# A change to a kernel

A Trainium2 kernel in raw Bass. Each change is traced through the code before it is run; then its result is given, and at the end why.

## The inputs

From the reference program:

~~~python
D_MODEL = 1024
BATCH = 1
SEQ = 128
DEPTH = 2
DEC_BATCH = 1
DEC_SEQ = 256
PAST_LEN = 128
GRID_W = 64
N_EVEN = (DEPTH + 1) // 2
N_ODD = DEPTH // 2
NORM_EPS = 1e-6
ROPE_BASE = 10000.0
HA = 4
DKA = 128
DVA = 128
GLA_CHUNK = 16
HB = 4
DKB = 128
DVB = 128
MLSTM_CHUNK = 64
HQ_C = 8
HKV_C = 2
G_C = HQ_C // HKV_C
HD_C = 64
WINDOW = 128
BAND_BLOCK = 128
H_D = 8
D_CQ = 384
D_C = 256
NOPE = 64
ROPE = 32
VD = 64
Q_BLOCK = 128
D_FF = -(-8 * D_MODEL // (3 * 256)) * 256
MIX_EVEN = HA * DVA + HB * DVB
MIX_ODD = HQ_C * HD_C + H_D * VD
EVEN_SPLITS = (HA * DKA, HA * DKA, HA * DKA, HA * DVA, HA * DVA, HB * DKB, HB * DKB, HB * DVB, HB * DVB, 4 * HB)
ODD_SPLITS = (HQ_C * HD_C, HKV_C * HD_C, HKV_C * HD_C, D_CQ, D_C, ROPE)
P_EVEN = sum(EVEN_SPLITS)
P_ODD = sum(ODD_SPLITS)
F32 = jnp.float32
kernel_name = 'hybrid_diffusion_prefix_trunk_step'
~~~

The reference program's inputs, by name, type and shape:

~~~text
x_prompt: float32 [1, 128, 1024]
x_sample: float32 [1, 256, 1024]
state_hgrn: float32 [1, 1, 2, 4, 128, 128]
state_mlstm_c: float32 [1, 1, 2, 4, 128, 128]
state_mlstm_n: float32 [1, 1, 2, 4, 128]
state_mlstm_m: float32 [1, 1, 2, 4]
cache_swa_k: float32 [1, 1, 128, 2, 64]
cache_swa_v: float32 [1, 1, 128, 2, 64]
cache_mla_ckv: float32 [1, 1, 128, 256]
cache_mla_krope: float32 [1, 1, 128, 32]
c: float32 [1, 1024]
c_ctx: float32 [1024]
w_in_even: float32 [1, 1024, 4624]
hgrn_lower_bounds: float32 [2, 2, 512]
hgrn_norm_g: float32 [1, 128]
mlstm_gate_bias: float32 [1, 4, 4]
mlstm_norm_g: float32 [1, 128]
w_out_even: float32 [1, 1024, 1024]
w_in_odd: float32 [1, 1024, 1440]
swa_sink: float32 [1, 8]
mla_q_norm_g: float32 [1, 384]
mla_w_uq: float32 [1, 384, 768]
mla_kv_norm_g: float32 [1, 256]
mla_w_uk: float32 [1, 256, 512]
mla_w_uv: float32 [1, 256, 512]
w_out_odd: float32 [1, 1024, 1024]
ada_w: float32 [2, 1024, 6144]
ada_b: float32 [2, 6144]
norm1_g: float32 [2, 1024]
norm2_g: float32 [2, 1024]
ffn_w1: float32 [2, 1024, 2816]
ffn_w3: float32 [2, 1024, 2816]
ffn_w2: float32 [2, 2816, 1024]
final_norm_g: float32 [1024]
~~~

## The kernel

This version passes the check below. Parts that the changes do not touch are left out, as marked.

~~~python
from contextlib import ExitStack
import numpy as np
import concourse.bass as bass
from concourse import mybir
F32 = mybir.dt.float32
F32R = mybir.dt.float32r
I32 = mybir.dt.int32
ALU = mybir.AluOpType
ACT = mybir.ActivationFunctionType
AX = mybir.AxisListType
P = 128
D = 1024
DT = D // P
TC = 128
TL = 256
T = TC + TL
NCH = T // P
H = 4
FF = 2816
FT = FF // P
WE = 4624
WO = 1440
EPS = 1e-6
HS = 8
TK = T + P
BIG = 1e30
TURN_LAG, VALUE_LAG = 3, 4
PR = TURN_LAG + 1
LEVELS = [0, 1, 2, 4, 8, 16, 32, 64]
ROWS = {}
# ... lines 31 to 36 left out
NROWS = _n
CONSTS = {}
# ... lines 39 to 43 left out
NCONST = _n
# ... lines 45 to 48 left out
NALL = _n
def shape_constants():
    out = np.zeros((P, NALL), np.float32)
    def put(name, value):
        a, k = CONSTS[name]
        out[:value.shape[0], a:a + k] = value.reshape(value.shape[0], k)
    put("ident", np.eye(P, dtype=np.float32))
    put("ones", np.ones((P, P), np.float32))
    put("strips", np.tile(np.eye(32, 2, dtype=np.float32), (4, 1)))
    pos = np.arange(TL)
    rows, cols = (pos // 64).astype(np.float32), (pos % 64).astype(np.float32)
    for name, d, n in (("swa", 64, 2), ("mla", 32, 4)):
# ... lines 61 to 73 left out
        put(name + "_cos", np.tile(cos, (n, 1)))
        put(name + "_sin", np.tile(sin, (n, 1)))
# ... lines 76 to 86 left out
    rep[96:] = np.tile(np.eye(32, dtype=np.float32), (1, 4))
    put("rep", rep)
    return out
ADA_PLACES = {"start": 4, "norm0": 1, "hgrn_norm": 1, "mlstm": 4, "mlstm_norm": 1, "norm1": 1, "ffn0": 10,
              "norm2": 1, "norm3": 1}
assert sum(ADA_PLACES.values()) == 24
VADA, VADA_UP = 2 * ADA_PLACES["ffn0"], 12
VADA_AT_UP = {3 + 3 * n // 2: n for n in range(VADA_UP)}
VADA_AT_DOWN = {n: VADA_UP + n for n in range(VADA - VADA_UP)}
def ada_pairs(place):
    at = 0
    for name, n in ADA_PLACES.items():
        if name == place:
            return range(at, at + n)
        at += n
    raise KeyError(place)
def plan_units():
    units = []
    add = lambda name, n, kt, cols, first=0: units.extend((name, first + i, kt, cols) for i in range(n))
    def ada(place):
        units.extend((f"ada{p // 12}", 2 * (p % 12) + i, DT, 256) for p in ada_pairs(place) for i in range(2))
# ... lines 108 to 134 left out
def build(nc, I, O):
    units = plan_units()
    RAW, SPLIT = 3, 2
# ... lines 138 to 143 left out
    with ctx:
        def sb(name, shape, dt=F32):
            return ctx.enter_context(nc.sbuf_tensor(name, shape, dt))
        def sem(name):
            return ctx.enter_context(nc.semaphore(name))
        X = sb("X", [P, DT, T])
# ... lines 150 to 156 left out
        ada_b_col = sb("ada_b_col", [P, 96])
        cond = sb("cond", [P, DT, 32])
        ada_row = sb("ada_row", [P, 2, 512])
        mod = sb("mod", [P, 2, 48, 2])
# ... lines 161 to 174 left out
        def overlay(tensors):
            with ExitStack() as phase:
                return [phase.enter_context(nc.sbuf_tensor(n, s, dt)) for n, s, dt in tensors]
        xtok, vec_rows, ada_rows = overlay([
            ("xtok", [P, NCH, D], F32), ("vec_rows", [P, P], F32), ("ada_rows", [96, P], F32)])
        HB = [P, H, T]
# ... lines 181 to 187 left out
            ("ckvf", [P, 2, T], F32), ("cq_hi", [P, 3, T], F32R), ("cq_lo", [P, 3, T], F32R),
            ("ckv_hi", [P, 2, TK], F32R), ("ckv_lo", [P, 2, TK], F32R), ("kr4", [P, TK], F32),
            ("qn", [P, 4, T], F32), ("qr", [P, 2, T], F32), ("kn", [P, 4, TK], F32), ("vm", [P, 4, 512], F32),
            ("krr", [P, T], F32), ("rt", [P, 2, TL], F32), ("pr", [P, PR, 512], F32), ("pT", [P, 2, 512], F32),
            ("cin_k", [P, P], F32), ("cin_c", [P, 256], F32), ("cin_r", [P, 4, 32], F32),
            ("out_k", [P, P], F32), ("out_c", [P, 256], F32), ("out_r", [P, 32], F32), ("st", [P, PR, 5, 4], F32)])
        u_hi, u_lo, sa, uf, vada_sum, vada_raw = overlay([
            ("u_hi", [P, FT, T], F32R), ("u_lo", [P, FT, T], F32R), ("sa", [P, 2, T], F32), ("uf", [P, 2, T], F32),
            ("vada_sum", [P, 4, 2, 256], F32), ("vada_raw", [P, 2, 2048], F32)])
        def cst(name):
            a, k = CONSTS[name]
            return const[:, a:a + k] if a < NCONST else const_odd[:, a - NCONST:a - NCONST + k]
        ident, ones = cst("ident"), cst("ones")
        flat = lambda t: t[:].rearrange("p a b -> p (a b)")
        kt4 = [flat(kf)[:, 0:512], flat(kf)[:, 512:1024], flat(kf)[:, 1024:1536], flat(q)[:, 1024:1536]]
# ... lines 203 to 212 left out
        G = gates[:, 0:48].rearrange("p (c j) -> p c j", c=NCH)
        LF = gates[:, 64:88].rearrange("p (c d h) -> p c d h", c=NCH, d=2)
        LE = gates[:, 96:120].rearrange("p (c d h) -> p c d h", c=NCH, d=2)
        GB = gates[:, 128:176].rearrange("p (c k h) -> p c k h", c=NCH, k=4)
        m_out = gates[0:4, 176:178]
        n_out = flat(SI)[0:1, 512:1536].rearrange("p (d h k) -> p d h k", d=2, h=H)
        QK = flat(kf)[:, 0:1280].rearrange("p (b n) -> p b n", b=2)
# ... lines 220 to 227 left out
        bank = [ctx.enter_context(nc.psum_tensor(f"bank{i}", [P, 512], F32)) for i in range(8)]
        class Ring:
            def __init__(self, name, banks):
                self.name, self.banks, self.n, self.at = name, banks, len(banks), {}
                self.done = sem(name + "_filled")
                self.free = [sem(f"{name}{b}_read") for b in banks]
            def fill(self, pe, key):
                m = self.at[key] = len(self.at)
                if m >= self.n:
                    pe.wait_ge(self.free[m % self.n], m // self.n)
                return bank[self.banks[m % self.n]]
            def filled(self, eng, key):
                eng.wait_ge(self.done, self.at[key] + 1)
                return bank[self.banks[self.at[key] % self.n]]
            def read(self, key):
                return self.free[self.at[key] % self.n]
            def was_read(self, eng, key):
                eng.wait_ge(self.read(key), self.at[key] // self.n + 1)
        dense = Ring("dense", [0, 1, 2])
        adas = Ring("ada", [3, 4])
        misc = Ring("misc", [5, 6, 7])
        pvs = Ring("pv", [4])
        S = {}
        def signal(*names):
            for n in names:
                S[n] = sem(n)
        signal("raw_in0", "raw_in1", "raw_in2", "hi_ready", "lo_ready", "half_used")
        signal("cond_clear", "const_in", "c_in", "rest_in", "rows_in", "adab_in", "small_in", "m0_in", "x_in", "state_in", "c0_in", "cache_in", "odd_in")
        signal("bounds_exp", "vada_part", "vada_ready")
        signal("sq_ready", "rstd_ready", "ht_ready", "hhi_ready", "h_ready")
        signal("uhi_ready", "u_ready")
        signal("pe_own", "dve_own", "act_own")
        signal("bounds_ready", "level_ready", "kfin_ready", "qi_ready",
               "s_out")
        signal("gates_log", "gates_ready", "gates_abs", "rows_m", "rows_done", "A_ready", "k_in_ready", "h_done", "m_sent", "c_sent")
# ... lines 263 to 273 left out
        vada_in = [sem("vada_in0"), sem("vada_in1")]
        raw_in = [S["raw_in0"], S["raw_in1"], S["raw_in2"]]
        first_vada = ada_pairs("ffn0")[0]
# ... lines 277 to 279 left out
        def mix_part(h, tile):
            kind, part, j = tile
            base = 0 if kind == "swa" else 4
            return h[:, base + 2 * j:base + 2 * j + 2, 0:P] if part == "ctx" else h[:, base + j, P:T]
        def mix_bank(bk, tile):
            return bk[:, 0:2 * P].rearrange("p (j t) -> p j t", j=2) if tile[1] == "ctx" else bk[:, 0:2 * P]
        marks = {}
        def mark(mm, key):
            marks[key] = len(marks) + 1
            mm.then_inc(S["half_used"], 1)
# ... lines 290 to 298 left out
                        job_tile.append((kind, "lat", j))
        ends = [(n == 0 or job_tile[n - 1] != job_tile[n], n == len(jobs) - 1 or job_tile[n + 1] != job_tile[n])
                for n in range(len(jobs))]
        def pv_at(n, h):
            kind, heads, t, _, _ = jobs[n]
            return (h - heads[0]) // 2 * P if t == 0 else (t - 1) * P
        vada_at_up = {3 * q + 6: q for q in range(VADA_UP // 2)}
        vada_at_down = {min(2 * q + 2, DT - 1): VADA_UP // 2 + q for q in range((VADA - VADA_UP) // 2)}
        starts = []
        for n, (kind, heads, t, _, _) in enumerate(jobs):
            starts.append({(i, 0) for i in range(2)} if t == 0 else ({(0, 0)} if t == 1 else set()))
        @block.tensor
        def _(pe):
            def raw_unit(u):
                pe.wait_ge(raw_in[u % RAW], raw_need[u])
                return raw[u % RAW][:, 0:2048].rearrange("p (k n) -> p k n", k=DT)
            def weight(u, kt, k, c, n=P):
                at = units[u][3] * k + c
                return w_hi[split_index[u] % SPLIT][:, at:at + n], w_lo[split_index[u] % SPLIT][:, at:at + n]
            def three(out, terms, first=True, last=True):
                for j, (s_hi, s_lo, m_hi, m_lo) in enumerate(terms):
                    pe.matmul(out, s_hi, m_hi, start=first and j == 0, stop=False)
                    pe.matmul(out, s_hi, m_lo, start=False, stop=False)
                    mm = pe.matmul(out, s_lo, m_hi, start=False, stop=last and j == len(terms) - 1)
                return mm
            def unit_ready(u):
                pe.wait_ge(S["lo_ready"], split_index[u] + 1)
            def features(key, u, c, k_tiles=DT, x=(h_hi, h_lo), n=T):
                out = dense.fill(pe, key)[:, 0:n]
                unit_ready(u)
                three(out, [(*weight(u, k_tiles, k, c), x[0][:, k, 0:n], x[1][:, k, 0:n]) for k in range(k_tiles)])\
                    .then_inc(dense.done, 1)
                release[u] = (dense.done, dense.at[key] + 1)
            def first_features(keys, u, ready):
                outs = [dense.fill(pe, key)[:, 0:T] for key in keys]
                unit_ready(u)
                for k in range(DT):
                    pe.wait_ge(S["h_ready"], ready + k + 1)
                    for i, out in enumerate(outs):
                        mm = three(out, [(*weight(u, DT, k, i * P), h_hi[:, k, :], h_lo[:, k, :])], k == 0, k == DT - 1)
                        if k == DT - 1:
                            mm.then_inc(dense.done, 1)
                release[u] = (dense.done, dense.at[keys[1]] + 1)
            def tokens(key, u, c, n, chunk, k_tiles=DT, x=(h_hi, h_lo), out=None, more=False, last=True):
                bk = dense.fill(pe, key) if out is None else out[0]
                at = 0 if out is None else out[1]
# ... lines 345 to 358 left out
            def turn(ring, key, parts):
                bk = ring.fill(pe, key)
                for at, src in parts:
                    rows, cols = src.shape
                    tr = pe.transpose(bk[0:cols, at:at + rows], src, const[0:rows, 0:rows])
                tr.then_inc(ring.done, 1)
            def vada_columns(q):
                out = adas.fill(pe, ("vada", q))
                pe.wait_ge(S["vada_ready"], 2 * q + 2)
                for j in range(4):
                    for c in range(2):
                        part = vada_sum[:, (2 * q + j // 2) % 4, c, j % 2 * P:j % 2 * P + P]
                        mm = pe.matmul(out[:, 2 * j + c:2 * j + c + 1], part, ones[:, 0:1],
                                       start=j == 0 and c == 0, stop=True, skip_group_check=True)
                mm.then_inc(adas.done, 1)
            def strips(out, i, w):
                for k in range(DT):
                    g = k % 4
                    mm = pe.matmul(out[32 * g:32 * g + 32, 256 * i:256 * i + 256], cond[:, k, :], w[:, k, :],
                                   start=i == 0 and k < 4, stop=k >= 4, skip_group_check=True)
                return mm
            columns_made = [0]
            def columns_to(end):
                while columns_made[0] < end:
                    p = columns_made[0]
                    out = adas.fill(pe, ("mod", p))
                    adas.was_read(pe, ("ada", p))
                    for j in range(4):
                        mm = pe.matmul(out[:, 2 * j:2 * j + 2], ada_row[:, p % 2, j * P:j * P + P], cst("strips"),
                                       start=j == 0, stop=True, skip_group_check=True)
                    mm.then_inc(adas.done, 1)
                    columns_made[0] += 1
            def modulation(place, pairs=None, between=None):
                for p in (ada_pairs(place) if pairs is None else pairs):
                    out = adas.fill(pe, ("ada", p))
                    for i in range(2):
                        u = number[(f"ada{p // 12}", 2 * (p % 12) + i)]
                        mm = strips(out, i, raw_unit(u))
                        if i == 0:
                            mark(mm, ("ada", p))
                            release[u] = (S["half_used"], marks[("ada", p)])
                            if between is not None:
                                between()
                                between = None
                    mm.then_inc(adas.done, 1)
                    release[u] = (adas.done, adas.at[("ada", p)] + 1)
                    columns_to(p)
            def stat(n):
                out = misc.fill(pe, ("stat", n))
                for i in range(2):
                    pe.wait_ge(S["sq_ready"], 2 * n + i + 1)
                    mm = pe.matmul(out[:, 0:T], ones, sq[:, i, :], start=i == 0, stop=i == 1)
                mm.then_inc(misc.done, 1)
            def out_projection(l, ready):
                first_features([("out", l, m) for m in range(2)], number[(f"out{l}", 0)], ready)
                for m in range(2, DT):
                    features(("out", l, m), number[(f"out{l}", m // 2)], m % 2 * P)
            def ffn(l, ready):
                first_features([("gate", l, 0), ("up", l, 0)], number[(f"up{l}", 0)], ready)
                for f in range(1, FT):
                    u = number[(f"up{l}", f)]
                    features(("gate", l, f), u, 0)
                    features(("up", l, f), u, P)
                    if f == 1:
                        columns_to(first_vada if l == 0 else 24)
                    if l == 0 and f in vada_at_up:
                        vada_columns(vada_at_up[f])
                for m in range(DT):
                    out = dense.fill(pe, ("down", l, m))[:, 0:T]
                    for half in range(2):
                        u = number[(f"down{l}", 2 * m + half)]
                        unit_ready(u)
                        for k in range(11):
                            f = 11 * half + k
                            if m == 0:
                                pe.wait_ge(S["u_ready"], FT * l + f + 1)
                            mm = three(out, [(*weight(u, 11, k, 0), u_hi[:, f, :], u_lo[:, f, :])],
                                       f == 0, f == FT - 1)
                        if half == 0:
                            mark(mm, ("half", l, m))
                            release[u] = (S["half_used"], marks[("half", l, m)])
                    mm.then_inc(dense.done, 1)
                    release[u] = (dense.done, dense.at[("down", l, m)] + 1)
                    if l == 0 and m in vada_at_down:
                        vada_columns(vada_at_down[m])
            pe.wait_ge(S["const_in"], 16)
            pe.wait_ge(S["c_in"], 32)
            turn(misc, "cond", [(0, vec_rows[0:2 * DT, :])])
            misc.was_read(pe, "cond")
            modulation("start", range(0, 1))
            pe.wait_ge(S["x_in"], 32)
# ... lines 450 to 458 left out
            out = misc.fill(pe, "rowb")
            pe.matmul(out[:, 0:32], ones[0:1, :], row_in[:, :], start=True, stop=True).then_inc(misc.done, 1)
            modulation("start", range(1, 3))
            stat(0)
# ... lines 463 to 469 left out
            def level(i):
                pe.wait_ge(S["level_ready"], i + 1)
                for c in range(NCH):
                    out = misc.fill(pe, ("level", i, c))
                    for h in range(H):
                        mm = pe.matmul(out[:, h * P:(h + 1) * P], Kd[:, h, c * P:(c + 1) * P],
                                       Qd[:, h, c * P:(c + 1) * P], start=h == 0, stop=h == H - 1,
                                       skip_group_check=True)
                    mm.then_inc(misc.done, 1)
# ... lines 479 to 554 left out
            def mix_norm(kind, n0, place, squares):
                pairs = ada_pairs(place)
                for h in range(H):
                    modulation(place, pairs[h:h + 1])
                    pe.wait_ge(S["mo_sq"], n0 + h + 1)
                    out = misc.fill(pe, (kind, h))
                    pe.matmul(out[:, 0:T], ones, squares[:, h, :], start=True, stop=True).then_inc(misc.done, 1)
            mix_norm("hg_norm", 0, "hgrn_norm", hg_sq)
            def qk(h):
                bk = dense.fill(pe, ("qk", h))
                blocks = [(0, 0), (1, 1), (1, 2), (2, 2)]
                for i, (s, t) in enumerate(blocks):
                    mm = pe.matmul(bk[:, i * P:(i + 1) * P], km[:, h, s * P:(s + 1) * P], qm[:, h, t * P:(t + 1) * P],
                                   start=i == 0, stop=i == 3, skip_group_check=True)
                mm.then_inc(dense.done, 1)
                bk = dense.fill(pe, ("qk10", h))
                pe.matmul(bk[:, 0:P], km[:, h, 2 * P:3 * P], qm[:, h, P:2 * P], start=True, stop=True)\
                    .then_inc(dense.done, 1)
            def decays(j):
# ... lines 574 to 577 left out
                M = row_M[:, d, :]
# ... lines 579 to 587 left out
            def sums(j):
# ... lines 589 to 619 left out
                pe.matmul(bk[0:1, P:2 * P], Ew[:, j % 2, at:at + 1], k_tok[:, h * P:(h + 1) * P],
                          start=False, stop=True, skip_group_check=True).then_inc(misc.done, 1)
            qk(0)
            pe.wait_ge(S["rows_done"], 2)
# ... lines 624 to 630 left out
                sums(j)
                modulation("mlstm", ada_pairs("mlstm")[j:j + 1])
            mix_norm("ml_norm", 4, "mlstm_norm", ml_sq)
            out_projection(0, 8)
            modulation("norm1", between=lambda: stat(1))
            ffn(0, 16)
            columns_made[0] = first_vada + VADA // 2
            modulation("norm2", between=lambda: stat(2))
            in1 = lambda i: number[("in1", i)]
            first_features([("qc", 0), ("qc", 1)], in1(0), 24)
            for j in range(2, 4):
                features(("qc", j), in1(1), j % 2 * P)
            features(("kc",), in1(2), 0)
# ... lines 644 to 648 left out
            def rotate(key, matrix, src):
                out = misc.fill(pe, key)
                pe.matmul(out[:, 0:TL], matrix, src, start=True, stop=True).then_inc(misc.done, 1)
# ... lines 652 to 656 left out
            def norm_of(key, k_tiles, n0):
                out = misc.fill(pe, key)
                for k in range(k_tiles):
                    pe.wait_ge(S["cq_sq"], n0 + k + 1)
                    mm = pe.matmul(out[:, 0:T], ones, sq[:, k % 2, :], start=k == 0, stop=k == k_tiles - 1)
                    if k < k_tiles - 1:
                        mark(mm, (key, k))
                mm.then_inc(misc.done, 1)
# ... lines 665 to 734 left out
            def turned(n, job):
                kind, heads, t, k0, nk = job
                pe.wait_ge(S["p_ready"], n + 1)
                w = len(heads) * nk
                turn(misc, ("pT", n), [(i * P, pr[:, n % PR, i * P:(i + 1) * P]) for i in range(w // P)])
# ... lines 740 to 826 left out
        def _(pool):
            for s, u in enumerate(split_units):
                n = units[u][2] * units[u][3]
                pool.wait_ge(S["hi_ready"], s + 1)
                pool.tensor_tensor(w_lo[s % SPLIT][:, 0:n], raw[u % RAW][:, 0:n],
                                   w_hi[s % SPLIT][:, 0:n].bitcast(F32), ALU.subtract).then_inc(S["lo_ready"], 1)
        @block.scalar
        def _(act):
            own = [0]
            split_at = [0]
            def step(ins):
                own[0] += 1
                ins.then_inc(S["act_own"], 1)
                act.wait_ge(S["act_own"], own[0])
            def split_to(end):
                while split_at[0] < min(end, len(split_units)):
                    s = split_at[0]
                    u = split_units[s]
                    n = units[u][2] * units[u][3]
                    act.wait_ge(raw_in[u % RAW], raw_need[u])
                    if s >= SPLIT:
                        act.wait_ge(*release[split_units[s - SPLIT]])
                    act.activation(w_hi[s % SPLIT][:, 0:n], raw[u % RAW][:, 0:n], ACT.Copy)\
                        .then_inc(S["hi_ready"], 1)
                    split_at[0] += 1
            def ahead(name, i, last=None):
                s = split_index[number[(name, i)]]
                split_to(min(s + SPLIT, last if last is not None else s + SPLIT))
            def end_of(name, n):
                return split_index[number[(name, n - 1)]] + 1
            def evacuate(ring, key, dst, src, func=ACT.Copy, **kw):
                bk = ring.filled(act, key)
                act.activation(dst, src(bk), func, **kw).then_inc(ring.read(key), 1)
            def square(src, i):
                act.activation(sq[:, i % 2, :], src, ACT.Square).then_inc(S["cq_sq"], 1)
            def norm(n, base):
                act.activation(table_col[:, :], eps_col[:, :], ACT.Ln)
                bk = misc.filled(act, ("stat", n))
                act.activation(rstd[:, 0, :], bk[:, 0:T], ACT.Ln, bias=eps_col[:, :], scale=1.0 / D)\
                    .then_inc(misc.read(("stat", n)), 1)
                misc.was_read(act, ("stat", n))
                act.activation(rstd[:, 0, :], rstd[:, 0, :], ACT.Exp, scale=-0.5).then_inc(S["rstd_ready"], 1)
                if n == 0:
                    split_to(SPLIT)
                if n < 4:
                    l, k = n // 2, 3 * (n % 2)
                    for m in range(DT):
                        act.wait_ge(S["ht_ready"], base + m + 1)
                        for c, a, b in ((1, 0, TC), (0, TC, T)):
                            ins = act.activation(h_hi[:, m, a:b], ht[:, m % 2, a:b], ACT.Identity,
                                                 bias=mod[:, l, 8 * k + m, c:c + 1])
                        ins.then_inc(S["hhi_ready"], 1)
            def out_projection(l, n):
                for m in range(DT):
                    ahead(f"out{l}", m // 2, end_of(f"up{l}", FT))
                split_to(split_index[number[(f"up{l}", 0)]] + SPLIT)
            def fetch_vada(step_key):
                if step_key in fetch_at:
                    n = fetch_at[step_key]
                    if n >= 2:
                        act.wait_ge(S["vada_ready"], n - 1)
                    p = first_vada + n // 2
                    at = 256 * (2 * (p % 12) + n % 2)
                    act.dma_start(vada_raw[:, n % 2, :].rearrange("p (k n) -> p k n", k=DT),
                                  I["ada_w"][p // 12].rearrange("(k p) n -> p k n", p=P)[:, :, at:at + 256])\
                        .then_inc(vada_in[n % 2], 16)
            def ffn(l, n):
                end = end_of(f"up{l}", FT)
                for f in range(FT):
                    ahead(f"up{l}", f)
                    if l == 0:
                        fetch_vada(("up", f))
                    bk = dense.filled(act, ("gate", l, f))
                    if f >= 2:
                        dense.was_read(act, ("up", l, f - 2))
                    act.activation(sa[:, f % 2, :], bk[:, 0:T], ACT.Silu).then_inc(dense.read(("gate", l, f)), 1)
                    dense.was_read(act, ("up", l, f))
                    act.activation(u_hi[:, f, :], uf[:, f % 2, :], ACT.Copy).then_inc(S["uhi_ready"], 1)
                for m in range(DT):
                    if l == 0:
                        fetch_vada(("down", m))
                    split_to(split_index[number[(f"down{l}", 2 * m + 1)]] + SPLIT)
                split_to(end_of(f"down{l}", 16) + SPLIT)
            def load_rows(name):
                at, k = ROWS[name]
                a = I[name]
                src = {1: lambda: a.rearrange("(r e) -> r e", e=P),
                       2: lambda: a.rearrange("n (r e) -> (n r) e", e=P),
                       3: lambda: a.rearrange("n d (r e) -> (n d r) e", e=P),
                       5: lambda: a.rearrange("b n d h e -> (b n d h) e")}[len(a.shape)]()
                act.dma_start(vec_rows[at:at + k, :], src)\
                    .then_inc(S["c_in" if name in ("c", "c_ctx") else "rows_in"], 16)
# ... lines 919 to 922 left out
            act.activation(cond[:, :, 0:2], bk[:, 0:2 * DT].rearrange("p (c k) -> p k c", c=2), ACT.Silu)\
                .then_inc(misc.read("cond"), 1)
            for name in list(ROWS)[2:]:
                load_rows(name)
# ... lines 927 to 935 left out
            act.wait_ge(S["bounds_ready"], 1)
            act.activation(bound_exp[:, 0:2, :], bound_exp[:, 0:2, :], ACT.Exp).then_inc(S["bounds_exp"], 1)
            split_to(1)
            norm(0, 0)
# ... lines 940 to 987 left out
            def head_rms(kind, src, squares):
                for h in range(H):
                    act.activation(squares[:, h, :], src[:, h, :], ACT.Square).then_inc(S["mo_sq"], 1)
                for h in range(H):
                    bk = misc.filled(act, (kind, h))
                    act.activation(squares[:, h, :], bk[:, 0:T], ACT.Ln, bias=eps_col[:, :], scale=1.0 / P)\
                        .then_inc(misc.read((kind, h)), 1)
                for h in range(H):
                    misc.was_read(act, (kind, h))
                    act.activation(squares[:, h, :], squares[:, h, :], ACT.Exp, scale=-0.5)\
                        .then_inc(S["mo_rstd"], 1)
            def head_high(h, base):
                act.wait_ge(S["ht_ready"], base + h + 1)
                act.activation(h_hi[:, base - 8 + h, :], ht[:, h % 2, :], ACT.Copy).then_inc(S["hhi_ready"], 1)
# ... lines 1002 to 1011 left out
            def take_qk(h):
                if h >= 2:
                    act.wait_ge(S["A_ready"], 2 * (h - 1))
                evacuate(dense, ("qk", h), QK[:, h % 2, 0:512], lambda b: b[:, :])
                evacuate(dense, ("qk10", h), QK[:, h % 2, 512:640], lambda b: b[:, 0:P])
            def decays(j):
                h, d = j // 2, j % 2
                bk = dense.filled(act, ("M", j))
                if j >= 2:
                    act.wait_ge(S["k_in_ready"], j - 1)
                    misc.filled(act, ("C", j - 2))
                cuts = (0, P, T, 512) if d == 0 else (0, P, 2 * P, 512)
                for c in range(NCH):
                    e = act.activation(Ew[:, j % 2, cuts[c]:cuts[c + 1]], bk[:, cuts[c]:cuts[c + 1]], ACT.Exp,
                                       scale=-1.0, bias=GB[:, c, d, h:h + 1])
                e.then_inc(dense.read(("M", j)), 1)
# ... lines 1028 to 1055 left out
            act.wait_ge(S["c_sent"], 32)
            ffn(0, 2)
            cache = [(cin_k[:], I["cache_swa_k"].rearrange("b n t h e -> (b n t) (h e)")),
                     (vt[:, 3, :], I["cache_swa_v"].rearrange("b n t h e -> (b n t) (h e)")),
                     (cin_c[:], I["cache_mla_ckv"].rearrange("b n t e -> (b n t) e"))]
            cache += [(cin_r[:, i, :], I["cache_mla_krope"].rearrange("b n t e -> (b n t) e")) for i in range(4)]
            adas.filled(act, ("vada", VADA // 2 - 1))
            act.dma_start(const_odd[:, :], I["shape_constants"][:, NCONST:NALL]).then_inc(S["odd_in"], 16)
            for dst, src in cache:
                act.dma_start(dst, src).then_inc(S["cache_in"], 16)
            norm(2, 24)
            end = end_of("uv", 2)
            for j in range(4):
# ... lines 1069 to 1174 left out
        def _(dve):
# ... lines 1176 to 1178 left out
            def step(ins):
                own[0] += 1
                ins.then_inc(S["dve_own"], 1)
                dve.wait_ge(S["dve_own"], own[0])
            biases_made = [0]
            def biases_to(end):
                while biases_made[0] < end:
                    p = biases_made[0]
                    l, t = p // 12, 4 * (p % 12)
                    bk = adas.filled(dve, ("mod", p))
                    dve.tensor_tensor(mod[:, l, t:t + 4, :], bk[:, 0:8].rearrange("p (j c) -> p j c", c=2),
                                      ada_b_col[:, 48 * l + t:48 * l + t + 4].unsqueeze(2).to_broadcast([P, 4, 2]),
                                      ALU.add).then_inc(adas.read(("mod", p)), 1)
                    adas.was_read(dve, ("mod", p))
                    biases_made[0] += 1
            def modulation(place, pairs=None):
                for p in (ada_pairs(place) if pairs is None else pairs):
                    bk = adas.filled(dve, ("ada", p))
                    if ("mod", p - 2) in adas.at:
                        adas.filled(dve, ("mod", p - 2))
                    dve.tensor_copy(ada_row[:, p % 2, :], bk[:, :]).then_inc(adas.read(("ada", p)), 1)
                    biases_to(p)
            def gains(n):
                l, k = n // 2, 1 + 3 * (n % 2)
                step(dve.tensor_scalar(gain[:, n], mod[:, l, 8 * k:8 * k + 8, :], 1.0, None, ALU.add))
                g = vec[:, ROWS[f"norm{n % 2 + 1}_g"][0] + 8 * l:][:, 0:8]
                step(dve.tensor_tensor(gain[:, n], gain[:, n], g.unsqueeze(2).to_broadcast([P, 8, 2]), ALU.mult))
            def norm(n, base, place):
                l, k = n // 2, 3 * (n % 2)
                def low(m):
                    dve.wait_ge(S["hhi_ready"], base + m + 1)
                    for c, a, b in ((1, 0, TC), (0, TC, T)):
                        ins = dve.scalar_tensor_tensor(h_lo[:, m, a:b], ht[:, m % 2, a:b], mod[:, l, 8 * k + m, c:c + 1],
                                                       h_hi[:, m, a:b].bitcast(F32), ALU.add, ALU.subtract)
                    ins.then_inc(S["h_ready"], 1)
                gains(n)
                dve.wait_ge(S["rstd_ready"], n + 1)
                for m in range(DT):
                    if m >= 2:
                        dve.wait_ge(S["h_ready"], base + m - 1)
                    for c, a, b in ((1, 0, TC), (0, TC, T)):
                        ins = dve.scalar_tensor_tensor(ht[:, m % 2, a:b], X[:, m, a:b], gain[:, n, m, c:c + 1],
                                                       rstd[:, 0, a:b], ALU.mult, ALU.mult)
                    ins.then_inc(S["ht_ready"], 1)
                    if m:
                        low(m - 1)
                    modulation(place, ada_pairs(place)[m:m + 1])
                low(DT - 1)
            def add_squares(n, m):
                if m == 0:
                    step(dve.tensor_tensor(sq[:, 0, :], X[:, 0, :], X[:, 0, :], ALU.mult))
                elif m < DT - 1:
                    step(dve.tensor_tensor(sq[:, 1, :], X[:, m, :], X[:, m, :], ALU.mult))
                    ins = dve.tensor_tensor(sq[:, 0, :], sq[:, 0, :], sq[:, 1, :], ALU.add)
                    if m < DT - 2:
                        step(ins)
                    else:
                        ins.then_inc(S["sq_ready"], 1)
                        dve.wait_ge(S["sq_ready"], 2 * n + 1)
                else:
                    dve.tensor_tensor(sq[:, 1, :], X[:, m, :], X[:, m, :], ALU.mult).then_inc(S["sq_ready"], 1)
            def residual(key, n, l, m, k):
                bk = dense.filled(dve, key)
                for c, a, b in ((1, 0, TC), (0, TC, T)):
                    ins = dve.scalar_tensor_tensor(X[:, m, a:b], bk[:, a:b], mod[:, l, 8 * k + m, c:c + 1],
                                                   X[:, m, a:b], ALU.mult, ALU.add)
                ins.then_inc(dense.read(key), 1)
                dense.was_read(dve, key)
                add_squares(n, m)
            def vada_product(n):
                w = vada_raw[:, n % 2, :].rearrange("p (k n) -> p k n", k=DT)
                dve.wait_ge(vada_in[n % 2], 16 * (n // 2 + 1))
                if n >= 4:
                    adas.filled(dve, ("vada", (n - 4) // 2))
                for k in range(DT):
                    for c in range(2):
                        total = vada_sum[:, n % 4, c, :]
                        done = 2 * DT * n + 2 * k + c
                        if k == 0:
                            dve.tensor_scalar(total, w[:, k, :], cond[:, k, c:c + 1], None, ALU.mult)\
                                .then_inc(S["vada_part"], 1)
                        else:
                            dve.wait_ge(S["vada_part"], done - 1)
                            ins = dve.scalar_tensor_tensor(total, w[:, k, :], cond[:, k, c:c + 1], total,
                                                           ALU.mult, ALU.add)
                            ins.then_inc(S["vada_part"], 1)
                dve.wait_ge(S["vada_part"], 2 * DT * (n + 1))
                dve.engine_nop().then_inc(S["vada_ready"], 1)
            def vada_bias(q):
                p = first_vada + q
                l, t = p // 12, 4 * (p % 12)
                bk = adas.filled(dve, ("vada", q))
                dve.tensor_tensor(mod[:, l, t:t + 4, :], bk[:, 0:8].rearrange("p (j c) -> p j c", c=2),
                                  ada_b_col[:, 48 * l + t:48 * l + t + 4].unsqueeze(2).to_broadcast([P, 4, 2]),
                                  ALU.add).then_inc(adas.read(("vada", q)), 1)
                adas.was_read(dve, ("vada", q))
            def ffn(l):
                def low_u(f):
                    dve.wait_ge(S["uhi_ready"], FT * l + f + 1)
                    dve.tensor_tensor(u_lo[:, f, :], uf[:, f % 2, :], u_hi[:, f, :].bitcast(F32), ALU.subtract)\
                        .then_inc(S["u_ready"], 1)
                for f in range(FT):
                    dense.was_read(dve, ("gate", l, f))
                    bk = dense.filled(dve, ("up", l, f))
                    if f >= 2:
                        dve.wait_ge(S["u_ready"], FT * l + f - 1)
                    dve.tensor_tensor(uf[:, f % 2, :], sa[:, f % 2, :], bk[:, 0:T], ALU.mult)\
                        .then_inc(dense.read(("up", l, f)), 1)
                    if f:
                        low_u(f - 1)
                    if l == 1 and f == 1:
                        biases_to(24)
                    if l == 0:
                        if f == 1:
                            biases_to(first_vada)
                        if f in VADA_AT_UP:
                            vada_product(VADA_AT_UP[f])
                        if f in vada_at_up:
                            vada_bias(vada_at_up[f])
                low_u(FT - 1)
                for m in range(DT):
                    if l == 0:
                        vada_product(VADA_AT_DOWN[m])
                    residual(("down", l, m), 2 * l + 2, l, m, 5)
                    if l == 0 and m in vada_at_down:
                        vada_bias(vada_at_down[m])
            dve.memset(eps_col[:, :], EPS).then_inc(S["dve_own"], 1)
            own[0] += 1
            dve.memset(cond[:, :, :], 0.0).then_inc(S["cond_clear"], 1)
            modulation("start", range(0, 1))
            for c in range(NCH):
                for g in range(2):
# ... lines 1311 to 1315 left out
            bk = misc.filled(dve, "ada_b")
            dve.tensor_copy(ada_b_col[:, :], bk[:, 0:96]).then_inc(misc.read("ada_b"), 1)
            bk = misc.filled(dve, "rowb")
            dve.tensor_copy(rowb[:, :], bk[:, 0:32]).then_inc(misc.read("rowb"), 1)
# ... lines 1320 to 1328 left out
            dve.tensor_tensor(bound_exp[:, 1, :], b1, bound_exp[:, 2, :], ALU.subtract).then_inc(S["bounds_ready"], 1)
            dve.wait_ge(S["bounds_exp"], 1)
            step(dve.tensor_tensor(bound_exp[:, 2, :], bound_exp[:, 0, :], bound_exp[:, 1, :], ALU.add))
            step(dve.reciprocal(bound_exp[:, 2, :], bound_exp[:, 2, :]))
# ... lines 1333 to 1346 left out
            def gate_step(i):
                G5 = G.rearrange("p c (d k h) -> p c d k h", d=2, k=2)
                if i == 1:
# ... lines 1350 to 1353 left out
                    dense.was_read(dve, "gates")
                    dve.engine_nop().then_inc(S["gates_ready"], 1)
                    step(dve.tensor_scalar(LF, G5[:, :, :, 1, :], 0.0, None, ALU.min))
                elif i == 2:
# ... lines 1358 to 1385 left out
            for i, L in enumerate(LEVELS):
# ... lines 1387 to 1391 left out
                else:
# ... lines 1393 to 1395 left out
                    A, B = 0, 1
# ... lines 1397 to 1446 left out
            def head_out(h, src, gate, g, squares, n0, base):
                dve.wait_ge(S["mo_rstd"], n0 + h + 1)
                dve.tensor_tensor(src[:, h, :], src[:, h, :], squares[:, h, :], ALU.mult).then_inc(S["mo_t"], 1)
                dve.wait_ge(S["mo_t"], n0 + h + 1)
                if h >= 2:
                    dve.wait_ge(S["h_ready"], base + h - 1)
                dve.scalar_tensor_tensor(ht[:, h % 2, :], src[:, h, :], g, gate[:, h, :], ALU.mult, ALU.mult)\
                    .then_inc(S["ht_ready"], 1)
            def head_low(h, base):
                dve.wait_ge(S["hhi_ready"], base + h + 1)
                dve.tensor_tensor(h_lo[:, base - 8 + h, :], ht[:, h % 2, :],
                                  h_hi[:, base - 8 + h, :].bitcast(F32), ALU.subtract).then_inc(S["h_ready"], 1)
            dve.wait_ge(S["s_out"], 16)
            def weights(j):
# ... lines 1461 to 1468 left out
                else:
                    dve.tensor_tensor(A[:, 0:2 * P], E[:, 0:2 * P], qk[:, 0:2 * P], ALU.mult)
                    ins = dve.tensor_tensor(A[:, 2 * P:], E[:, 2 * P:], qk[:, 3 * P:5 * P], ALU.mult)
                ins.then_inc(S["A_ready"], 1)
                bk = misc.filled(dve, ("ss", j))
                dve.tensor_tensor(qs[j % 2], qm[:, h, P:T], bk[:, 0:TL], ALU.mult).then_inc(misc.read(("ss", j)), 1)
# ... lines 1475 to 1482 left out
            for j in range(2 * H):
# ... lines 1484 to 1494 left out
                if d == 0:
                    dve.engine_nop().then_inc(S["h_done"], 1)
                else:
                    dve.tensor_tensor(hm[:, h, :], hm[:, h, :], hf, ALU.add).then_inc(S["h_done"], 1)
# ... lines 1499 to 1512 left out
            dense.was_read(dve, ("out", 0, 7))
            norm(1, 16, "norm1")
            dve.wait_ge(S["s_out"], 16)
            dve.wait_ge(S["m_sent"], 16)
            dve.wait_ge(S["c_sent"], 32)
            ffn(0)
            biases_made[0] = first_vada + VADA // 2
            norm(2, 24, "norm2")
            def rope(i):
                x = (qc[:, i, P:T] if i < 4 else kT[:, P:T] if i == 4 else kr4[:, P:T] if i == 5
                     else qr[:, i - 6, P:T])
                kind = "swa" if i < 5 else "mla"
                if i == 4:
                    dense.was_read(dve, ("kc",))
                bk = misc.filled(dve, ("rot", i))
                dve.tensor_tensor(rt[:, 0, :], x, cst(kind + "_cos"), ALU.mult)
                dve.tensor_tensor(rt[:, 1, :], bk[:, 0:TL], cst(kind + "_sin"), ALU.mult)\
                    .then_inc(misc.read(("rot", i)), 1)
                misc.was_read(dve, ("rot", i))
                dve.tensor_tensor(x, rt[:, 0, :], rt[:, 1, :], ALU.add).then_inc(S["roped"], 1)
                dve.wait_ge(S["roped"], i + 1)
# ... lines 1534 to 1606 left out
_INS = ["x_prompt", "x_sample", "state_hgrn", "state_mlstm_c", "state_mlstm_n", "state_mlstm_m",
# ... lines 1608 to 1611 left out
_OUTS = [(1, TC, D), (1, TL, D), (1, 1, 2, H, P, P), (1, 1, 2, H, P, P), (1, 1, 2, H, P), (1, 1, 2, H),
         (1, 1, TC, 2, 64), (1, 1, TC, 2, 64), (1, 1, TC, 256), (1, 1, TC, 32)]
def kernel(**inputs):
# ... lines 1615 to 1617 left out
    arrays, I, O = {}, {}, []
    for name in _INS + ["shape_constants"]:
        a = np.ascontiguousarray(inputs[name] if name in inputs else shape_constants())
        arrays[f"in_{name}"] = a
        I[name] = nc.dram_tensor(f"in_{name}", a.shape, mybir.dt.from_np(a.dtype), kind="ExternalInput").ap()
    for i, shape in enumerate(_OUTS):
        O.append(nc.dram_tensor(f"out_{i}", shape, F32, kind="ExternalOutput").ap())
# ... lines 1625 to 1628 left out
~~~

## The check

Each version is built for the chip and then run in the instruction-level simulator with its race detector on. The run must end, and the outputs must be finite and agree with the reference within bounds. A version can fail by a data race, a semaphore race, a deadlock, NaN or inf, wrong values, a read of memory that it has not written, or a refusal by the build. The simulator fills memory that was never written with NaN and refuses most reads of bytes that still belong to an earlier tile. The race detector takes semaphore waits and drains, with what follows from them, as order. Queue order serves between TensorE's matmuls and transposes, except in the row-tile case below; on another engine it does not order a compute instruction's write after an earlier compute instruction's read, whatever the distance. It also counts as data races, when nothing orders them, two engines on one PSUM bank and 32-partition quadrant, reads included; two matmuls from different row tiles of one tiling mode into one bank and quadrant; and two Pool instructions in which different Q7 cores both read or both write the same 16 partitions, the cores being counted from each operand's start partition. A wait on an engine's compute instruction covers its earlier compute instructions. Most reads of SBUF or PSUM bytes last written under another tensor's name are refused, padding included.

## Change 1, to the kernel above

~~~diff
--- before.py
+++ after.py
@@ -191,9 +191,9 @@
             ("krr", [P, T], F32), ("rt", [P, 2, TL], F32), ("pr", [P, PR, 512], F32), ("pT", [P, 2, 512], F32),
             ("cin_k", [P, P], F32), ("cin_c", [P, 256], F32), ("cin_r", [P, 4, 32], F32),
             ("out_k", [P, P], F32), ("out_c", [P, 256], F32), ("out_r", [P, 32], F32), ("st", [P, PR, 5, 4], F32)])
-        u_hi, u_lo, sa, uf, vada_sum, vada_raw = overlay([
+        u_hi, u_lo, sa, uf, vada_raw = overlay([
             ("u_hi", [P, FT, T], F32R), ("u_lo", [P, FT, T], F32R), ("sa", [P, 2, T], F32), ("uf", [P, 2, T], F32),
-            ("vada_sum", [P, 4, 2, 256], F32), ("vada_raw", [P, 2, 2048], F32)])
+            ("vada_raw", [P, 2, 2048], F32)])
         def cst(name):
             a, k = CONSTS[name]
             return const[:, a:a + k] if a < NCONST else const_odd[:, a - NCONST:a - NCONST + k]
@@ -253,7 +253,7 @@
                 S[n] = sem(n)
         signal("raw_in0", "raw_in1", "raw_in2", "hi_ready", "lo_ready", "half_used")
         signal("cond_clear", "const_in", "c_in", "rest_in", "rows_in", "adab_in", "small_in", "m0_in", "x_in", "state_in", "c0_in", "cache_in", "odd_in")
-        signal("bounds_exp", "vada_part", "vada_ready")
+        signal("bounds_exp", "vada_half")
         signal("sq_ready", "rstd_ready", "ht_ready", "hhi_ready", "h_ready")
         signal("uhi_ready", "u_ready")
         signal("pe_own", "dve_own", "act_own")
@@ -302,7 +302,7 @@
         def pv_at(n, h):
             kind, heads, t, _, _ = jobs[n]
             return (h - heads[0]) // 2 * P if t == 0 else (t - 1) * P
-        vada_at_up = {3 * q + 6: q for q in range(VADA_UP // 2)}
+        vada_at_up = {3 * q + 5: q for q in range(VADA_UP // 2)}
         vada_at_down = {min(2 * q + 2, DT - 1): VADA_UP // 2 + q for q in range((VADA - VADA_UP) // 2)}
         starts = []
         for n, (kind, heads, t, _, _) in enumerate(jobs):
@@ -362,15 +362,17 @@
                     rows, cols = src.shape
                     tr = pe.transpose(bk[0:cols, at:at + rows], src, const[0:rows, 0:rows])
                 tr.then_inc(ring.done, 1)
-            def vada_columns(q):
-                out = adas.fill(pe, ("vada", q))
-                pe.wait_ge(S["vada_ready"], 2 * q + 2)
-                for j in range(4):
-                    for c in range(2):
-                        part = vada_sum[:, (2 * q + j // 2) % 4, c, j % 2 * P:j % 2 * P + P]
-                        mm = pe.matmul(out[:, 2 * j + c:2 * j + c + 1], part, ones[:, 0:1],
-                                       start=j == 0 and c == 0, stop=True, skip_group_check=True)
-                mm.then_inc(adas.done, 1)
+            def vada_half(n):
+                p = first_vada + n // 2
+                if n % 2 == 0:
+                    vada_out[0] = adas.fill(pe, ("ada", p))
+                pe.wait_ge(vada_in[n % 2], 16 * (n // 2 + 1))
+                mm = strips(vada_out[0], n % 2, vada_raw[:, n % 2, :].rearrange("p (k n) -> p k n", k=DT))
+                if n % 2:
+                    mm.then_inc(adas.done, 1)
+                else:
+                    mm.then_inc(S["vada_half"], 1)
+            vada_out = [None]
             def strips(out, i, w):
                 for k in range(DT):
                     g = k % 4
@@ -419,10 +421,12 @@
                     u = number[(f"up{l}", f)]
                     features(("gate", l, f), u, 0)
                     features(("up", l, f), u, P)
+                    if l == 0 and f in VADA_AT_UP:
+                        vada_half(VADA_AT_UP[f])
                     if f == 1:
                         columns_to(first_vada if l == 0 else 24)
                     if l == 0 and f in vada_at_up:
-                        vada_columns(vada_at_up[f])
+                        columns_to(first_vada + vada_at_up[f] + 1)
                 for m in range(DT):
                     out = dense.fill(pe, ("down", l, m))[:, 0:T]
                     for half in range(2):
@@ -439,8 +443,10 @@
                             release[u] = (S["half_used"], marks[("half", l, m)])
                     mm.then_inc(dense.done, 1)
                     release[u] = (dense.done, dense.at[("down", l, m)] + 1)
+                    if l == 0:
+                        vada_half(VADA_AT_DOWN[m])
                     if l == 0 and m in vada_at_down:
-                        vada_columns(vada_at_down[m])
+                        columns_to(first_vada + vada_at_down[m] + 1)
             pe.wait_ge(S["const_in"], 16)
             pe.wait_ge(S["c_in"], 32)
             turn(misc, "cond", [(0, vec_rows[0:2 * DT, :])])
@@ -634,7 +640,6 @@
             out_projection(0, 8)
             modulation("norm1", between=lambda: stat(1))
             ffn(0, 16)
-            columns_made[0] = first_vada + VADA // 2
             modulation("norm2", between=lambda: stat(2))
             in1 = lambda i: number[("in1", i)]
             first_features([("qc", 0), ("qc", 1)], in1(0), 24)
@@ -883,9 +888,11 @@
             def fetch_vada(step_key):
                 if step_key in fetch_at:
                     n = fetch_at[step_key]
-                    if n >= 2:
-                        act.wait_ge(S["vada_ready"], n - 1)
                     p = first_vada + n // 2
+                    if n >= 2 and n % 2:
+                        adas.filled(act, ("ada", p - 1))
+                    elif n >= 2:
+                        act.wait_ge(S["vada_half"], n // 2)
                     at = 256 * (2 * (p % 12) + n % 2)
                     act.dma_start(vada_raw[:, n % 2, :].rearrange("p (k n) -> p k n", k=DT),
                                   I["ada_w"][p // 12].rearrange("(k p) n -> p k n", p=P)[:, :, at:at + 256])\
@@ -1059,7 +1066,7 @@
                      (vt[:, 3, :], I["cache_swa_v"].rearrange("b n t h e -> (b n t) (h e)")),
                      (cin_c[:], I["cache_mla_ckv"].rearrange("b n t e -> (b n t) e"))]
             cache += [(cin_r[:, i, :], I["cache_mla_krope"].rearrange("b n t e -> (b n t) e")) for i in range(4)]
-            adas.filled(act, ("vada", VADA // 2 - 1))
+            adas.filled(act, ("ada", first_vada + VADA // 2 - 1))
             act.dma_start(const_odd[:, :], I["shape_constants"][:, NCONST:NALL]).then_inc(S["odd_in"], 16)
             for dst, src in cache:
                 act.dma_start(dst, src).then_inc(S["cache_in"], 16)
@@ -1245,33 +1252,6 @@
                 ins.then_inc(dense.read(key), 1)
                 dense.was_read(dve, key)
                 add_squares(n, m)
-            def vada_product(n):
-                w = vada_raw[:, n % 2, :].rearrange("p (k n) -> p k n", k=DT)
-                dve.wait_ge(vada_in[n % 2], 16 * (n // 2 + 1))
-                if n >= 4:
-                    adas.filled(dve, ("vada", (n - 4) // 2))
-                for k in range(DT):
-                    for c in range(2):
-                        total = vada_sum[:, n % 4, c, :]
-                        done = 2 * DT * n + 2 * k + c
-                        if k == 0:
-                            dve.tensor_scalar(total, w[:, k, :], cond[:, k, c:c + 1], None, ALU.mult)\
-                                .then_inc(S["vada_part"], 1)
-                        else:
-                            dve.wait_ge(S["vada_part"], done - 1)
-                            ins = dve.scalar_tensor_tensor(total, w[:, k, :], cond[:, k, c:c + 1], total,
-                                                           ALU.mult, ALU.add)
-                            ins.then_inc(S["vada_part"], 1)
-                dve.wait_ge(S["vada_part"], 2 * DT * (n + 1))
-                dve.engine_nop().then_inc(S["vada_ready"], 1)
-            def vada_bias(q):
-                p = first_vada + q
-                l, t = p // 12, 4 * (p % 12)
-                bk = adas.filled(dve, ("vada", q))
-                dve.tensor_tensor(mod[:, l, t:t + 4, :], bk[:, 0:8].rearrange("p (j c) -> p j c", c=2),
-                                  ada_b_col[:, 48 * l + t:48 * l + t + 4].unsqueeze(2).to_broadcast([P, 4, 2]),
-                                  ALU.add).then_inc(adas.read(("vada", q)), 1)
-                adas.was_read(dve, ("vada", q))
             def ffn(l):
                 def low_u(f):
                     dve.wait_ge(S["uhi_ready"], FT * l + f + 1)
@@ -1286,22 +1266,22 @@
                         .then_inc(dense.read(("up", l, f)), 1)
                     if f:
                         low_u(f - 1)
-                    if l == 1 and f == 1:
-                        biases_to(24)
                     if l == 0:
-                        if f == 1:
-                            biases_to(first_vada)
-                        if f in VADA_AT_UP:
-                            vada_product(VADA_AT_UP[f])
+                        if f in VADA_AT_UP and VADA_AT_UP[f] % 2:
+                            p = first_vada + VADA_AT_UP[f] // 2
+                            modulation("ffn0", range(p, p + 1))
                         if f in vada_at_up:
-                            vada_bias(vada_at_up[f])
+                            biases_to(first_vada + vada_at_up[f] + 1)
+                    if f == 1:
+                        biases_to(first_vada if l == 0 else 24)
                 low_u(FT - 1)
                 for m in range(DT):
-                    if l == 0:
-                        vada_product(VADA_AT_DOWN[m])
                     residual(("down", l, m), 2 * l + 2, l, m, 5)
+                    if l == 0 and VADA_AT_DOWN[m] % 2:
+                        p = first_vada + VADA_AT_DOWN[m] // 2
+                        modulation("ffn0", range(p, p + 1))
                     if l == 0 and m in vada_at_down:
-                        vada_bias(vada_at_down[m])
+                        biases_to(first_vada + vada_at_down[m] + 1)
             dve.memset(eps_col[:, :], EPS).then_inc(S["dve_own"], 1)
             own[0] += 1
             dve.memset(cond[:, :, :], 0.0).then_inc(S["cond_clear"], 1)
@@ -1516,7 +1496,6 @@
             dve.wait_ge(S["m_sent"], 16)
             dve.wait_ge(S["c_sent"], 32)
             ffn(0)
-            biases_made[0] = first_vada + VADA // 2
             norm(2, 24, "norm2")
             def rope(i):
                 x = (qc[:, i, P:T] if i < 4 else kT[:, P:T] if i == 4 else kr4[:, P:T] if i == 5
~~~

### Trace

1. Hunks in order.
 - The overlay loses `vada_sum`; `vada_raw` moves down 8 KiB.
 - Semaphores `vada_part` and `vada_ready` go; `vada_half` comes.
 - `vada_at_up` becomes `3 * q + 5`.
 - PE `vada_columns` becomes `vada_half`: strips from `vada_raw` into ring `adas` (banks 3 and 4) under key `("ada", p)`.
 - PE `ffn` calls `vada_half` and `columns_to`.
 - The two assignments of `columns_made` and `biases_made` go.
 - ACT `fetch_vada` waits on `adas.filled` or `vada_half`.
 - The ACT wait before the cache loads takes key `("ada", 21)`.
 - DVE `vada_product` and `vada_bias` go; `modulation` and `biases_to` replace them.

2. Constants. `ADA_PLACES` gives `first_vada` = 4+1+1+4+1+1 = 12, so ffn0 holds pairs 12 to 21. `VADA_AT_UP` maps f = 3,4,6,7,9,10,12,13,15,16,18,19 to halves 0 to 11. `VADA_AT_DOWN` maps m = 0..7 to halves 12 to 19. `vada_at_up` is 5,8,11,14,17,20 to q = 0..5. `vada_at_down` is 2:6, 4:7, 6:8, 7:9.

3. Operands of the new matmuls. `strips` takes `cond[:, k, :]` ([128, 32]) and `vada_raw` as [128, 8, 256], both fp32 in SBUF, with output 32 partitions by 256 columns. `cond` is cleared whole and filled in columns 0:2. `start=i == 0 and k < 4` opens each of the four quadrants once in half 0, and half 1 uses the other 256 columns. Per the Trainium skill on PSUM, a `first_mm` clears the bits over the bank and written quadrants; half 1 then finds clear bits in columns 256:512 and overwrites at its first k. This is legal as long as no other fill enters that bank between the halves.

4. Ring order before ffn(0). `modulation` fills ada0, ada1, mod0, ada2, mod1, up to ada11, mod10; then f = 1 makes mod11. Indices reach 23. In the up loop: f = 3 fills ada12 (index 24, bank 3), f = 4 finishes it, f = 5 fills mod12 (25, bank 4), f = 6 fills ada13 (26). The last is mod17 at f = 20, index 35. Every fill there completes before the next begins, so the k-th increment of `adas.done` belongs to index k-1. DVE copies ada12 at f = 4 and makes its bias at f = 5; PE's `was_read` for mod12 is met by the copy. No wait points forward there.

5. Down loop on PE, with `vada_half` called before `columns_to`.
 - m = 0: half 12 fills ada18, index 36, bank 3. m = 1: half 13 ends it, done = 37.
 - m = 2: half 14 fills ada19, index 37, bank 4, and increments only `vada_half`. Then `columns_to(19)` fills mod18, index 38, bank 3, and its `mm.then_inc(adas.done, 1)` makes done = 38.
 - m = 3: half 15 ends ada19, done = 39.
 
 So mod18, filled later, signals earlier. Index 37 is complete only at 39, while `filled` for it waits for `self.at[key] + 1` = 38. The same happens to ada20 (39) against mod19 (40), and ada21 (41) against mod20 (42).

6. Does the inversion hang DVE? At m = 2, `biases_to(19)` waits for done ≥ 39, which PE reaches at the end of m = 3. `dense` has three banks and DVE has already read down 2, so PE can run down 3 and half 15. The wait is met late. At m = 4 it is 41, from half 17 at m = 5; at m = 6 it is 43, from half 19. mod21 (43) waits for the copy of ada21, which DVE does at m = 7. No cycle through DVE.

7. Does DVE read ada19 too early? At m = 3 it asks for 38, but at m = 2 it had waited for 39, which covers half 15. ada20 and ada21 are covered likewise. DVE's values stand.

8. ACT has no such earlier wait. In `fetch_vada`, n = 17 runs `adas.filled(act, ("ada", p - 1))` with p = 20, thus ada19: done ≥ 38. That value comes from mod18 at m = 2, while half 15, the last reader of `vada_raw[:, 1, :]`, stands after down 3. The DMA for n = 17 writes that slot. Fetch n = 19 waits for ada20, done ≥ 40, which mod19 gives at m = 4, before half 17 at m = 5.

9. Could another ACT wait order the DMA after half 15? Before step m of its down loop ACT has split through down unit 2m, whose slot needs unit 2m-2: the `half_used` mark in the middle of down m-1 on PE. At m = 4 that is the middle of down 3, still before half 15. Only from m = 5 does the mark of down 4 cover it. `fetch_at` is left out; the printed up-loop waits do not fix its down keys. A fetch one step ahead of use puts n = 17 at m = 4, unordered.

10. The wait after the loop does not depend on `fetch_at`. `adas.filled(act, ("ada", first_vada + VADA // 2 - 1))` is ada21, index 41, done ≥ 42. Done reaches 41 with half 17, and 42 with mod20 at m = 6; half 19, which reads `vada_raw[:, 1, :]`, comes after down 7. The final `split_to` needs release of down unit 15, which is `dense.done` of down 7, emitted before half 19. So the DMAs to `cin_k`, `vt`, `cin_c`, `cin_r` and `const_odd` may start while half 19 reads. `vada_raw` lies at 73,728 to 90,112 bytes into its overlay (2 × 33,792 + 2 × 3,072 before it). In the other overlay the printed tensors from `ckvf` to `pT` alone take about 64,000 bytes, with more before them in unprinted lines, so the cache buffers lie near the same range; the exact overlap is not shown.

11. Remaining places. Even fetches wait for `vada_half` ≥ n // 2: halves 0, 2, ..., n-2 count exactly n/2, sound. Removed product waits, but for the one on `vada_in` that moves to PE, carried only `vada_sum`. After ffn, `columns_made` and `biases_made` both reach 22, as the removed assignments set. ada22 takes index 44, bank 3, the same parity as before (34).

12. Forecast: the ring's single counter is met out of order in the down loop, so ACT's waits for ada19, ada20 and ada21 pass one fill early, and DMAs into `vada_raw` slot 1 or overlaid buffers are unordered with PE's strips. A data race is met first; a hang through `fetch_at` is the smaller possibility.

Verdict before the run: it fails with a data race (chance of passing: 8 in 100).

### Result

The version failed with a data race.

~~~text
RaceCondition: Single-core race (core 0)
WRITE(vada_raw) without proper synchronization with prior op WRITE(vada_raw) that updates vada_in1 to 128, but this WRITE only waited on vada_in1 >= 112. Both are SDMA packets (numbered per (queue, engine) ring, over the whole run, in the order their producers registered them): prior is packets on HWDGE queue of Activation (qActDynamicHW) engines 0,1,2,3,4,5,6,7,8,9,10,11,12,13,14,15 (#38 on engine 0); current is packets on HWDGE queue of Activation (qActDynamicHW) engines 0,1,2,3,4,5,6,7,8,9,10,11,12,13,14,15 (#40 on engine 0): same ring (engine 0), but no packet from #38 up to (not including [cut]
Prior Instruction I-8556 : ACT DMACopy wait:S[ada_filled]>=37 out=[dt.float32@vada_raw_set+2048:[[4096, 128], [256, 8], [1, 256]]] in=[dt.float32@in_ada_w_set+6295296:[[6144, 128], [786432, 8], [1, 256]]] queue=qActDynamicHW mode=Copy oob_is_err=True cce_op=AluOpType.bypass single_packet=False ant_dge_precooked=True  update:S[vada_in1]+=16
Current Instruction I-8572 : ACT DMACopy wait:S[ada_filled]>=38 out=[dt.float32@vada_raw_set+2048:[[4096, 128], [256, 8], [1, 256]]] in=[dt.float32@in_ada_w_set+6295808:[[6144, 128], [786432, 8], [1, 256]]] queue=qActDynamicHW mode=Copy oob_is_err=True cce_op=AluOpType.bypass single_packet=False ant_dge_precooked=True  update:S[vada_in1]+=16
~~~

## Trying a fix

Step 8 found it, from step 5's inversion. The current DMA, n = 17, waits for ada_filled >= 38, a count mod18 supplies before half 15. The prior DMA, n = 15, takes vada_in1 to 128; only >= 112 is covered. Each mod fill must follow its finished pair.

~~~diff
--- before.py
+++ after.py
@@ -304,5 +304,5 @@
             return (h - heads[0]) // 2 * P if t == 0 else (t - 1) * P
         vada_at_up = {3 * q + 5: q for q in range(VADA_UP // 2)}
-        vada_at_down = {min(2 * q + 2, DT - 1): VADA_UP // 2 + q for q in range((VADA - VADA_UP) // 2)}
+        vada_at_down = {2 * q + 1: VADA_UP // 2 + q for q in range((VADA - VADA_UP) // 2)}
         starts = []
         for n, (kind, heads, t, _, _) in enumerate(jobs):
~~~

The map becomes 1:6, 3:7, 5:8, 7:9, so ada18 to mod21 take indices 36 to 43 and signal in that order. The waits for ada19, ada20 and ada21 become 39, 41 and 43, each supplied by its odd half, the cache loads included. PE now waits for DVE's copy in the same step, which needs only the finished down and pair, so no cycle appears. Left-out users of the overlays are the remaining, smaller risk. Chance of passing: 87 in 100.

The patched version passed the check.

The run bears out the indices: the race is gone, and no hang or overlay fault appeared. It was not run on a chip. The patch cures the fault; PE gives up some lead over DVE at m = 1, 3 and 5. "must follow its finished pair" held for mod18 before too; for a `filled` wait to mean its own fill, no other fill of `adas` may signal between a pair's halves. DVE's copy "needs only the finished down and pair" omits `("mod", p - 2)`, already filled.

## Why change 1 failed

`Ring.filled` counts increments of one semaphore, so it means "this fill" only if fills finish in fill order (rule from the code). In the first kernel ACT waited on `vada_ready`, and each `vada` fill ended before the next began.

A chip is exposed too: the Trainium skill on DMA says that a later DMA is not ordered after an earlier one's write even on one queue, and half 15 may multiply wrong weights.

The trace in hindsight. The forecast was right. Step 5 found the inverted counts and step 8 the exact wait; both recount correctly. Step 8 pairs the DMA with half 15's read, while the message pairs it with half 15's fetch; one missing order causes both. Steps 5 and 8 decide the case, and they hold.

Step 9 guessed the place of the fetch, since `fetch_at` is left out; the result settles that no other wait orders it. The hang in step 12 did not appear.

Step 10's second fault, the wait for ada21 met by mod20, was not reported, and its overlap rests on left-out lines. The patched version lacks it: ada21 becomes index 42 and its wait 43, given by half 19.

To carry over. When a fill that is completed in parts joins a ring with one counting semaphore, check that no later fill of that ring signals before its last part; otherwise a wait for the first fill can pass early, and unless another wait covers that last part, as DVE's wait at m = 2 did, what stands behind it is unordered: here a DMA into a buffer still in use.
